# Forgetting-attention and block-attention branches, gated merge and output projection

A Trainium2 kernel in Tile, and a series of changes to it. Each change is traced through the code, then its result is given.

The kernel normalises a 512 by 1024 input and keeps it as high and low float32r parts, `Gh` and `Gl`, so that a projection takes three matmuls for each contraction tile, summed in PSUM. Weights stream through four `wr` slots under `pump`, which interleaves the DMA loads with the splits done in `prep`. The two attention branches transpose P blocks on TensorE, multiply them with `VT` and leave gated pairs `Y`, which `br_mm` projects. The gates and the output projection use seven half-size products over block sums and weight combinations instead of eight, with `st[1]` and `st[3]` collecting several products. Tile accesses are tracked so that every read waits for its write, slots of a tag pass on only after release, and `tc.issue_after` adds ordering on one engine.

## The inputs

The reference program's inputs, by name, type and shape:

~~~text
x: float32 [1, 512, 1024]
norm_g: float32 [1, 1024]
w_in: float32 [1, 1024, 6152]
b_f: float32 [1, 8]
b_gate: float32 [1, 2, 1024]
fox_q_g: float32 [1, 64]
fox_k_g: float32 [1, 64]
moba_q_g: float32 [1, 64]
moba_k_g: float32 [1, 64]
w_fox: float32 [1, 512, 1024]
w_moba: float32 [1, 512, 1024]
w_out: float32 [1, 1024, 1024]
~~~

## The kernel

This version passes the check below. Parts that the changes do not touch are left out, as marked.

~~~python
from contextlib import ExitStack
import concourse.bass as bass
import concourse.tile as tile
from concourse import mybir
from concourse._compat import with_exitstack
F32 = mybir.dt.float32
F32R = mybir.dt.float32r
AF = mybir.ActivationFunctionType
OP = mybir.AluOpType
AX = mybir.AxisListType
P = 128
S = 512
D = 1024
NT = S // P
KT = D // P
HD = 64
CW = 256
EPS = 1e-6
NEG = -3.0e38
WARM = 8
WR = 4
C_NG, C_BG, C_FQ, C_FK, C_MQ, C_MK, C_BF, C_GQ, C_GK, C_END = 0, 8, 24, 25, 26, 27, 28, 36, 52, 68
@with_exitstack
def fox_moba_kernel(ctx: ExitStack, tc, xT, x, w_in, w_fl, w_fox, w_moba, w_out, cst, rope, out):
    nc = tc.nc
    V, A, G, T = nc.vector, nc.scalar, nc.gpsimd, nc.tensor
    con = ctx.enter_context(tc.tile_pool(name="con", bufs=1))
    sb = ctx.enter_context(tc.tile_pool(name="sb", bufs=1))
    dr = ctx.enter_context(tc.tile_pool(name="dr", bufs=1, space=bass.MemoryType.DRAM))
    ps = ctx.enter_context(tc.tile_pool(name="ps", bufs=1, space=bass.MemoryType.PSUM))
    stage = {}
    def enter(name):
        if stage:
            stage.pop("guard").__exit__(None, None, None)
        stage["guard"] = tc.tile_pool(name=name, bufs=1, reuse_waits="tile")
        stage["pool"] = stage["guard"].__enter__()
    def t2(tag, bufs, name, shape=(P, 512), dt=F32):
        pool = stage["pool"] if tag in ("qs", "pt", "pc", "ys") else sb
        return pool.tile(list(shape), dt, name=name, tag=tag, bufs=bufs)
    def pst(tag, bufs, name):
        return ps.tile([P, 512], F32, name=name, tag=tag, bufs=bufs)
    def pj(name):
        return pst("pj", 2, name)
    def tp(name):
        return pst("tp", 3, name)
    XT, RAW = {}, {}
    def first_loads():
        def xt(eng, k):
            XT[k] = t2("y", 15, f"xt{k}")
            eng.dma_start(out=XT[k], in_=xT[:, k, :])
        def w(k0, k1):
            hf = k0 // 4
            if hf not in RAW:
                RAW[hf] = sb.tile([P, 4, CW], F32, name=f"wr_fqa{hf}", tag="wr", bufs=WR)
            nc.sync.dma_start(out=RAW[hf][:, k0 - 4 * hf:k1 - 4 * hf], in_=w_in[0, :, k0:k1, :])
# ... lines 56 to 66 left out
    cs = con.tile([P, C_END], F32, name="cs")
    rp = con.tile([P, NT, 32], F32, name="rp")
    wfl = con.tile([P, KT, 8], F32, name="wfl")
    def col(c, n=1):
        return cs[:, c:c + n]
    ident = con.tile([P, P], F32, name="ident")
    triU = con.tile([P, P], F32, name="triU")
    ones = con.tile([P, P], F32, name="ones")
    mask = con.tile([P, 512], F32, name="mask")
# ... lines 76 to 93 left out
    Gh = con.tile([P, KT, S], F32R, name="Gh")
    Gl = con.tile([P, KT, S], F32R, name="Gl")
    Z = {}
    def split_x(*ks):
        for k in ks:
            xt = XT[k]
            zh, zl = Z[k] = [stage["pool"].tile([P, S], F32R, name=f"Z{hl}{k}") for hl in "hl"]
            A.activation(zh, xt, AF.Copy, scale=col(C_NG + k))
            V.scalar_tensor_tensor(zl, xt, col(C_NG + k), zh.bitcast(F32), op0=OP.mult, op1=OP.subtract)
    chunks = {}
    def split(src, n, name, half=False):
        hi = sb.tile([P, 4, 264], F32R, name=f"wh_{name}", tag="wh", bufs=4)
        lo = sb.tile([P, 4, 264], F32R, name=f"wl_{name}", tag="wl", bufs=4)
        A.activation(hi[:, :, 0:n], src, AF.Copy)
        for eng, q in ((V, slice(0, 2)), (G, slice(2, 4))) if half else ((V, slice(0, 4)),):
            eng.tensor_tensor(out=lo[:, q, 0:n], in0=src[:, q], in1=hi[:, q, 0:n].bitcast(F32), op=OP.subtract)
        return hi, lo
    def load_fl(name, c0, hf):
        raw = sb.tile([P, 4, CW], F32, name=f"wr_{name}{hf}", tag="qk", bufs=4)
        nc.sync.dma_start(out=raw, in_=w_in[c0 // CW, :, 4 * hf:4 * hf + 4, :])
        hi, lo = split(raw, CW, f"{name}{hf}")
        f = wfl[:, 4 * hf:4 * hf + 4, :]
        A.activation(hi[:, :, CW:264], f, AF.Copy)
        V.tensor_tensor(out=lo[:, :, CW:264], in0=f, in1=hi[:, :, CW:264].bitcast(F32), op=OP.subtract)
        chunks.setdefault(name, []).append((hi, lo))
    def first_split(hf, between):
        raw = RAW[hf]
        hi = sb.tile([P, 4, 264], F32R, name=f"wh_fqa{hf}", tag="wh", bufs=4)
        lo = sb.tile([P, 4, 264], F32R, name=f"wl_fqa{hf}", tag="wl", bufs=4)
        for q, xs in enumerate(between):
# ... lines 124 to 126 left out
            else:
                A.activation(hi[:, k, :CW], raw[:, k], AF.Copy)
            V.tensor_tensor(out=lo[:, k, :CW], in0=raw[:, k], in1=hi[:, k, :CW].bitcast(F32), op=OP.subtract)
            split_x(*xs)
        chunks.setdefault("fqa", []).append((hi, lo))
    COLS = {}
    off = 0
    for nm in ("fq", "fk", "fv", "fz", "mq", "mk", "mv", "mz"):
        for hfn in ("a", "b"):
            COLS[nm + hfn] = off
            off += CW
    for nm in ("ga", "gb"):
        for i in range(4):
            COLS[f"{nm}{i}"] = off
            off += CW
    HALF = [False]
    loads, preps, first_prep = [], [], {}
    done = {"loads": 0, "preps": 0}
    def pump(i):
        while True:
            j = done["loads"]
            if j < len(loads) and (j < WR or loads[j - WR][1] < done["preps"]):
                loads[j][0]()
                done["loads"] += 1
            elif done["preps"] < len(preps) and done["preps"] <= i + 3:
                preps[done["preps"]]()
                done["preps"] += 1
            else:
                return
    def stream(name):
# ... lines 157 to 160 left out
        if name == "WO":
            group_o()
            return
        w, n, cnt = ((w_fox, int(name[2]), 1) if name[:2] == "wf" else (w_moba, int(name[2]), 1) if name[:2] == "wm"
                     else (w_in, COLS[name] // CW, 2))
        for hf in range(cnt):
            raw = {}
            def load(hf=hf, raw=raw):
                raw[0] = sb.tile([P, 4, CW], F32, name=f"wr_{name}{hf}", tag="wr", bufs=WR)
                nc.sync.dma_start(out=raw[0], in_=w[n, :, 4 * hf:4 * hf + 4, :])
            def prep(hf=hf, raw=raw):
                chunks.setdefault(name, []).append(split(raw[0], CW, f"{name}{hf}", HALF[0] and name[1] in "qkvz"))
            loads.append((load, len(preps)))
            preps.append(prep)
    ms2 = con.tile([P, NT, 2], F32, name="ms2")
    mm = con.tile([P, NT], F32, name="mm")
    r = con.tile([P, NT], F32, name="r")
    e2 = con.tile([P, NT], F32, name="e2")
    mh = con.tile([P, 8], F32, name="mh")
    def x_stats():
        G.memset(mh, -0.5)
        for t in range(NT):
            for hf in range(2):
                xt = t2("y", 15, f"x{t}{hf}")
                nc.sync.dma_start(out=xt, in_=x[t * P:(t + 1) * P, hf * 512:(hf + 1) * 512])
                j = t2("u", 4, "junk")
                A.activation(j, xt, AF.Square, accum_out=ms2[:, t, hf:hf + 1])
        V.tensor_add(mm, ms2[:, :, 0], ms2[:, :, 1])
        V.tensor_scalar(mm, mm, 1.0 / D, EPS, op0=OP.mult, op1=OP.add)
        V.tensor_scalar(e2, mm, EPS, None, op0=OP.mult)
        G.tensor_tensor(out=r, in0=mm, in1=mh[:, :NT], op=OP.pow)
    rbc = con.tile([P, S], F32, name="rbc")
    def norm_row():
        p = pst("lg", 2, "p_rbc")
        for t in range(NT):
            T.transpose(p[:, t * P:(t + 1) * P], r[:, t:t + 1].to_broadcast([P, P]), ident)
        A.activation(rbc, p, AF.Copy)
    def normalise(*ks):
        for k in ks:
            V.scalar_tensor_tensor(XT[k], XT[k], col(C_NG + k), rbc, op0=OP.mult, op1=OP.mult)
            A.activation(Gh[:, k, :], XT[k], AF.Copy)
            V.tensor_tensor(out=Gl[:, k, :], in0=XT[k], in1=Gh[:, k, :].bitcast(F32), op=OP.subtract)
    HT = S // 2
    S_dram = [dr.tile([4, P, 4, HT], F32, name=f"s_dram{hl}") for hl in "hl"]
    S_AT = {"S3": 0, "S2": 1, "S1": 2, "S4": 3}
    SB = []
    def make_sums(k):
        def tl(tag, dt=F32):
            return t2("y", 15, f"sum_{tag}", dt=dt)
        a, b = XT[k], XT[k + 4]
        out = []
        f0, f1 = tl("sf"), tl("sf")
        s3, s2, s1, s4 = f0[:, 0:HT], f0[:, HT:S], f1[:, 0:HT], f1[:, HT:S]
        for o, x, y, op in ((s3, a[:, 0:HT], a[:, HT:S], OP.subtract), (s1, a[:, HT:S], b[:, HT:S], OP.add),
                            (s2, s1, a[:, 0:HT], OP.subtract), (s4, b[:, 0:HT], s2, OP.subtract)):
            V.tensor_tensor(out=o, in0=x, in1=y, op=op)
        for i, f in enumerate((f0, f1)):
            hl = [tl("sh", F32R), tl("sl", F32R)]
            A.activation(hl[0], f, AF.Copy)
            V.tensor_tensor(out=hl[1], in0=f, in1=hl[0].bitcast(F32), op=OP.subtract)
            out.extend((d[2 * i:2 * i + 2, :, k, :].rearrange("s p t -> p s t"),
                        t.bitcast(F32).rearrange("p (s t) -> p s t", t=HT)) for d, t in zip(S_dram, hl))
        def store():
            for d, t in out:
                A.dma_start(out=d, in_=t)
        return store
    def load_sums():
        for i in range(4):
            SB.append([stage["pool"].tile([P, 4, HT], F32R, name=f"S{i}{hl}") for hl in "hl"])
            for d, t in zip(S_dram, SB[i]):
                nc.gpsimd.dma_start(out=t.bitcast(F32), in_=d[i])
    def left(what, k):
        if what[0] == "S":
            return [x[:, k] for x in SB[S_AT[what]]]
        t, kk = int(what[1]) - 1, 4 * (int(what[2]) - 1) + k
        return [x[:, kk, t * HT:(t + 1) * HT] for x in (Gh, Gl)]
    QN, VT = {}, {}
    xf = con.tile([P, NT, 8], F32, name="xf")
    def mm3(o, pairs, lo_first=False):
        n = len(pairs)
        for i, (a, b) in enumerate(pairs):
            T.matmul(o, a, b, start=(i == 0), stop=(i == n - 1))
    def unit_mm(p, name, t, hfs=(0, 1), first=True, last=True):
        n = 264 if name == "fka" else CW
        for hf in hfs:
            hi, lo = chunks[name][hf]
            for k in range(4):
                kk = 4 * hf + k
                st = slice(t * P, (t + 1) * P)
                T.matmul(p[:, :n], Gh[:, kk, st], hi[:, k, :n], start=(kk == 0), stop=False)
                T.matmul(p[:, :n], Gh[:, kk, st], lo[:, k, :n], start=False, stop=False)
                T.matmul(p[:, :n], Gl[:, kk, st], hi[:, k, :n], start=False, stop=(kk == KT - 1))
    def evac_qk(p, name, t):
        if name not in QN:
            QN[name] = sb.tile([P, NT, CW], F32, name=f"qn_{name}", tag="qk", bufs=4)
        A.activation(QN[name][:, t, :], p[:, :CW], AF.Copy)
        if name == "fka":
            V.scalar_tensor_tensor(xf[:, t, :], p[:, CW:264], r[:, t:t + 1], col(C_BF, 8),
                                   op0=OP.mult, op1=OP.add)
        if t % 2:
            norm_qk(name, slice(t - 1, t + 1))
            if name[0] == "m":
                do_rope(name, slice(t - 1, t + 1))
    def norm_qk(name, ts):
        qn = QN[name][:, ts, :]
        sq = t2("u", 4, "sq", (P, 2, CW))
        ss = sb.tile([P, 2, 4], F32, name="ss", tag="ss", bufs=4)
        ff = sb.tile([P, 2, 4], F32, name="ff", tag="ff", bufs=4)
        A.activation(sq, qn, AF.Square)
        V.tensor_reduce(out=ss, in_=sq.rearrange("p t (h d) -> p t h d", d=HD), axis=AX.X, op=OP.add)
        if name in ("fqa", "fka"):
            V.scalar_tensor_tensor(ss, ss, 1.0 / HD, e2[:, ts, None].to_broadcast([P, 2, 4]), op0=OP.mult, op1=OP.add)
        else:
            V.tensor_scalar(ss, ss, 1.0 / HD, EPS, op0=OP.mult, op1=OP.add)
        f2 = ff.rearrange("p t h -> p (t h)")
        G.tensor_tensor(out=f2, in0=ss.rearrange("p t h -> p (t h)"), in1=mh, op=OP.pow)
        q3 = qn.rearrange("p t (h d) -> p (t h) d", d=HD)
        G.tensor_tensor(out=q3, in0=q3, in1=f2[:, :, None].to_broadcast([P, 8, HD]), op=OP.mult)
    def evac_v(p, name, t):
        if name not in VT:
            VT[name] = sb.tile([P, NT, 4, P], F32R, name=f"v_{name}", tag="v", bufs=2)
        v = VT[name]
        pv = p[:, :CW].rearrange("p (h d) -> p h d", d=HD)
        A.activation(v[:, t, :, 0:HD], pv, AF.Copy)
        V.tensor_tensor(out=v[:, t, :, HD:P], in0=pv, in1=v[:, t, :, 0:HD].bitcast(F32), op=OP.subtract)
    CA = {}
    def rope_tables():
        nc.sync.dma_start(out=rp, in_=rope)
        for nm, c in (("mq", C_GQ), ("mk", C_GK)):
            tab = con.tile([P, NT, 32], F32, name=f"tab_{nm}")
            g = col(c, 16)
            G.tensor_tensor(out=tab[:, :, 0:16], in0=rp[:, :, 0:16],
                            in1=g[:, None, :].to_broadcast([P, NT, 16]), op=OP.mult)
            G.tensor_tensor(out=tab[:, :, 16:24], in0=rp[:, :, 16:24],
                            in1=g[:, None, 8:16].to_broadcast([P, NT, 8]), op=OP.mult)
            G.tensor_tensor(out=tab[:, :, 24:32], in0=rp[:, :, 24:32],
                            in1=g[:, None, 0:8].to_broadcast([P, NT, 8]), op=OP.mult)
            CA[nm] = tab
    def do_rope(name, ts):
        qn = QN[name][:, ts, :].rearrange("p t (h d) -> p t h d", d=HD)
        tab = CA[name[:2]]
        ra = stage["pool"].tile([P, 2, 4, 16], F32, name="ra", tag="ra", bufs=2)
        rb = stage["pool"].tile([P, 2, 4, 16], F32, name="rb", tag="rb", bufs=1)
# ... lines 304 to 322 left out
    def unit(name, t):
        def go():
            p = pj(f"pj_{name}{t}")
            unit_mm(p, name, t)
            if name[1] == "v":
                evac_v(p, name, t)
            else:
                evac_qk(p, name, t)
        return go
    def tr_mm(p, name, c):
        cc = slice(c * P, (c + 1) * P)
        for hf in range(2):
            hi, lo = chunks[name][hf]
            for k in range(4):
                kk = 4 * hf + k
                gh, gl = Z[kk] if name[0] == "f" else (Gh[:, kk, :], Gl[:, kk, :])
                T.matmul(p, hi[:, k, cc], gh, start=(kk == 0), stop=False)
                T.matmul(p, hi[:, k, cc], gl, start=False, stop=False)
                T.matmul(p, lo[:, k, cc], gh, start=False, stop=(kk == KT - 1))
    ZS = {}
    def unit_z(name, c):
        def go():
            p = (tp if name == "fzb" else pj)(f"pz_{name}{c}")
            tr_mm(p, name, c)
            z = t2("y", 15, f"zs_{name}{c}")
            s = t2("u", 4, "sg")
            if name[0] == "f":
                V.tensor_tensor(out=z, in0=p, in1=rbc, op=OP.mult)
                A.activation(s, z, AF.Tanh, scale=0.5)
                V.scalar_tensor_tensor(z, s, 1.0, z, op0=OP.add, op1=OP.mult)
            else:
                A.activation(s, p, AF.Tanh, scale=0.5)
                V.scalar_tensor_tensor(z, s, 1.0, p, op0=OP.add, op1=OP.mult)
            ZS[name[0], 2 * (name[2] == "b") + c] = z
        return go
    LR = con.tile([64, S], F32R, name="LR")
    KLt, Q2t = {}, {}
    def zero_kl():
        for o in range(2):
            Q2t[o] = stage["pool"].tile([P, S], F32R, name=f"Q2{o}")
        for b in range(2):
            for o in range(2):
                KLt.setdefault(o, []).append(stage["pool"].tile([P, S], F32R, name=f"KL{o}{b}"))
        for o in range(2):
            rows = slice(HD, P) if o == 0 else slice(0, HD)
            for tl in KLt[o] + [Q2t[o]]:
                G.memset(tl[rows, :].bitcast(F32), 0.0)
    FG = []
    def forget_exp():
        f2 = xf.rearrange("p t h -> p (t h)")
        FG.extend(stage["pool"].tile([P, NT * 8], F32, name=f"fg_{i}") for i in range(7))
        na, e = FG[:2]
        V.tensor_scalar(na, f2, -1.0, None, op0=OP.mult)
        V.tensor_tensor(out=na, in0=na, in1=f2, op=OP.min)
        A.activation(e, na, AF.Exp)
    def forget():
# ... lines 379 to 381 left out
        pre = stage["pool"].tile([P, NT, 8], F32, name="fg_pre")
# ... lines 383 to 399 left out
        c8 = stage["pool"].tile([P, NT, 8], F32, name="c8")
        ch = stage["pool"].tile([P, NT, 8], F32R, name="ch")
        cl = stage["pool"].tile([P, NT, 8], F32R, name="cl")
# ... lines 403 to 416 left out
    def moba_begin():
        for o in range(2):
            rows = slice(HD, HD + 32) if o == 0 else slice(0, 32)
            for tl in KLt[o]:
                G.memset(tl[rows, :].bitcast(F32), 0.0)
    Y = {}
    mkn = con.tile([P, 16, 4], F32, name="negm")
    rs = con.tile([P, 16, 4], F32, name="rsum")
    ri = con.tile([P, 16, 4], F32, name="rinv")
    R_dram = dr.tile([16, NT, P], F32, name="r_dram")
    def attn_group(br, half, gq, gk):
# ... lines 428 to 431 left out
        st = {}
        def Tr(pr):
            def go():
                pq, pk = tp("p_qT"), tp("p_kT")
                for t in range(NT):
                    T.transpose(pq[:, t * P:(t + 1) * P], qn[:, t, pr * P:(pr + 1) * P], ident)
                for t in range(NT):
                    T.transpose(pk[:, t * P:(t + 1) * P], kn[:, t, pr * P:(pr + 1) * P], ident)
                for o in range(2):
                    h = 2 * pr + o
                    me, ot = (slice(0, HD), slice(HD, P)) if o == 0 else (slice(HD, P), slice(0, HD))
                    qs = t2("qs", 4, "QS", dt=F32R)
                    kh = t2("qs", 4, "KH", dt=F32R)
                    kl = KLt[o][pr]
                    A.activation(qs[me, :], pq[me, :], AF.Copy, scale=gq[me, :])
                    V.scalar_tensor_tensor(qs[ot, :], pq[me, :], gq[me, :], qs[me, :].bitcast(F32),
                                           op0=OP.mult, op1=OP.subtract)
                    A.activation(kh[me, :], pk[me, :], AF.Copy, scale=gk[me, :])
                    nc.scalar.dma_start(out=kh[ot, :].bitcast(F32), in_=kh[me, :].bitcast(F32))
                    V.scalar_tensor_tensor(kl[me, :], pk[me, :], gk[me, :], kh[me, :].bitcast(F32),
                                           op0=OP.mult, op1=OP.subtract)
                    q2 = qs
                    if fox:
                        q2 = Q2t[o]
                        lr = slice(HD, HD + 4) if o == 0 else slice(0, 4)
                        hh = hb + h
                        nc.sync.dma_start(out=q2[lr, :].bitcast(F32), in_=LR[hh:32:8, :].bitcast(F32))
                        nc.sync.dma_start(out=kl[lr, :].bitcast(F32), in_=LR[32 + hh:64:8, :].bitcast(F32))
                        nc.scalar.dma_start(out=q2[me, :].bitcast(F32), in_=qs[me, :].bitcast(F32))
                    st[h] = (qs, kh, kl, q2)
            return go
        def Aa(h):
            def go():
                qs, kh, kl, q2 = st[h]
                hh = hb + h
                pts = []
                for i in range(NT):
                    n = P * (i + 1)
                    lg = pst("lg", 2, "lg")
                    qt = slice(i * P, (i + 1) * P)
                    T.matmul(lg[:, :n], qs[:, qt], kh[:, :n], start=True, stop=False)
                    T.matmul(lg[:, :n], q2[:, qt], kl[:, :n], start=False, stop=True)
                    pt = stage["pool"].tile([P, n], F32, name=f"p{i}", tag=f"p{i}", bufs=2)
                    V.tensor_tensor_reduce(pt, lg[:, :n], mask[:, 512 - n:512], -0.125, 3.0e38,
                                           op0=OP.add, op1=OP.min, accum_out=mkn[:, hh, i:i + 1])
                    A.activation(pt, pt, AF.Exp, bias=mkn[:, hh, i:i + 1], scale=-1.0,
                                 accum_out=rs[:, hh, i:i + 1])
                    pts.append(pt)
                st[h] = pts
                if h % 2:
                    inverse_sums(h // 2)
                elif h:
                    sums_in(0)
            return go
        def inverse_sums(pr):
            h0 = hb + 2 * pr
            V.reciprocal(ri[:, h0:h0 + 2, :], rs[:, h0:h0 + 2, :])
        def sums_out(pr):
            h0 = hb + 2 * pr
            p = tp("p_ri")
            T.transpose(p[:8, :P], ri[:, h0:h0 + 2, :].rearrange("p h t -> p (h t)"), ident)
            rt = sb.tile([8, P], F32, name="rinv_t", tag="rinv_t", bufs=1)
            A.activation(rt, p[:8, :P], AF.Copy, scale=0.5)
            A.dma_start(out=R_dram[h0:h0 + 2].rearrange("h t p -> (h t) p"), in_=rt)
        def sums_in(pr):
            if last and pr:
                return
            rb = st["r", pr] = stage["pool"].tile([P, S], F32, name="rinv_bc", tag="rinv_bc", bufs=1)
            for o in range(2):
                A.dma_start(out=rb[o * HD:(o + 1) * HD, :],
                            in_=R_dram[hb + 2 * pr + o].rearrange("t p -> (t p)").partition_broadcast(HD))
        def Bb(h):
            def go():
                pts, vt = st[h], VT[f"{br}v{half}"]
                o = h % 2
                pv = pst("pv", 1, "pv")
                def blk(dst, i, j):
                    T.transpose(dst, pts[i][:, j * P:(j + 1) * P], ident)
                def spl(p, n):
                    tag, w, bufs = ("pt", 512, 4) if n == 512 else ("pc", 256, 2)
                    hi = t2(tag, bufs, "pth", (P, w), F32R)
                    lo = t2(tag, bufs, "ptl", (P, w), F32R)
                    A.activation(hi[:, :n], p[:, :n], AF.Copy)
                    V.tensor_tensor(out=lo[:, :n], in0=p[:, :n], in1=hi[:, :n].bitcast(F32), op=OP.subtract)
                    return hi, lo
                def pvm(j, hl, c0, n, start, stop):
                    T.matmul(pv[:, P * j:P * j + n], vt[:, j, h, :], hl[0][:, c0:c0 + n], start=start, stop=False)
                    T.matmul(pv[:, P * j:P * j + n], vt[:, j, h, :], hl[1][:, c0:c0 + n], start=False, stop=stop)
                pa = tp("p_a")
                for i in range(4):
                    blk(pa[:, i * P:(i + 1) * P], i, 0)
                pb = tp("p_b")
                for i in range(1, 4):
                    blk(pb[:, (i - 1) * P:i * P], i, 1)
                blk(pb[:, 384:512], 3, 3)
                ha = spl(pa, 512)
                hbb = spl(pb, 512)
                pc = tp("p_cc")
                for i in range(2, 4):
                    blk(pc[:, (i - 2) * P:(i - 1) * P], i, 2)
                hc = spl(pc, 256)
                pvm(0, ha, 0, 512, True, False)
                pvm(1, hbb, 0, 384, False, False)
                pvm(3, hbb, 384, 128, False, False)
                pvm(2, hc, 0, 256, False, True)
                pr = h // 2
                if o == 0:
                    st["y", pr] = t2("u", 4, "ypair") if last and pr else t2("ys", 1, "ypair")
                y = st["y", pr]
                me, ot = (slice(0, HD), slice(HD, P)) if o == 0 else (slice(HD, P), slice(0, HD))
                sh = t2("u", 4, "ysh")
                A.activation(sh[me, :], pv[ot, :], AF.Copy)
                V.tensor_tensor(out=y[me, :], in0=pv[me, :], in1=sh[me, :], op=OP.add)
                if o == 0 and not (last and pr):
                    sums_out(pr)
                elif pr:
                    sums_in(1)
            return go
        def Yp(pr):
            def go():
                y = st["y", pr]
                gp = 2 * (half == "b") + pr
                yh = t2("y", 15, f"yh{br}{gp}", dt=F32R)
                yl = t2("y", 15, f"yl{br}{gp}", dt=F32R)
                if last and pr:
                    zr, rb = ZS[br, gp], pst("lg", 2, "p_rinv")
                    h0 = hb + 2 * pr
                    rw = t2("u", 4, "rinv_w")
                    for o in range(2):
                        G.tensor_scalar(rw.rearrange("p (t o d) -> p t o d", o=2, d=HD)[:, :, o, :],
                                        ri[:, h0 + o, :, None].to_broadcast([P, NT, HD]), 0.5, None, op0=OP.mult)
                    for t in range(NT):
                        T.transpose(rb[:, t * P:(t + 1) * P], rw[:, t * P:(t + 1) * P], ident)
                    V.tensor_tensor(out=zr, in0=zr, in1=rb, op=OP.mult)
                else:
                    zr = st["r", pr]
                    G.tensor_tensor(out=zr, in0=ZS[br, gp], in1=zr, op=OP.mult)
                V.tensor_tensor(out=y, in0=y, in1=zr, op=OP.mult)
                A.activation(yh, y, AF.Copy)
                V.tensor_tensor(out=yl, in0=y, in1=yh.bitcast(F32), op=OP.subtract)
                Y[br, gp] = (yh, yl)
            return go
        return ([Tr(0)], [Aa(0), Aa(1), Tr(1), Bb(0), Aa(2), Bb(1), Yp(0), Aa(3)], [Bb(2), Bb(3)], [Yp(1)])
    FS, MG = {}, {}
    def br_mm(p, name, br, c):
        hi, lo = chunks[name][0]
        cc = slice(c * P, (c + 1) * P)
        for k in range(4):
            yh, yl = Y[br, k]
            T.matmul(p, hi[:, k, cc], yh, start=(k == 0), stop=False)
            T.matmul(p, hi[:, k, cc], yl, start=False, stop=False)
            T.matmul(p, lo[:, k, cc], yh, start=False, stop=(k == 3))
    def unit_f(i, c):
        def go():
            j = 2 * i + c
            p = pj(f"pf{j}")
            br_mm(p, f"wf{i}", "f", c)
            if j == 0:
                f = sb.tile([P, 4, S], F32, name="f03", tag="v", bufs=2)
                FS[0], FS[1] = f[:, 0:2, :], f[:, 2:4, :]
            elif j in (4, 6):
                FS[j // 2] = sb.tile([P, 2, S], F32, name=f"f{j}", tag="qk", bufs=4)
            A.activation(FS[i][:, c, :], p, AF.Copy)
        return go
    SG = {}
    PRODUCTS = (("A11", 1), ("S3", 3), ("A12", 2), ("S2", 1), ("S1", 1), ("A22", 3), ("S4", 1))
    groups = {}
    def group(name):
        ga, i = name[1] == "A", int(name[2])
        wa, wb = (f"g{'a' if ga else 'b'}{i}", f"g{'a' if ga else 'b'}{i + 2}")
        st = {}
        R, B = {}, {}
        base = len(preps)
        def sub(o, a, b):
            V.tensor_tensor(out=o, in0=a, in1=b, op=OP.subtract)
        def load(key, nm, hf):
            def go():
                R[key] = sb.tile([P, 4, CW], F32, name=f"wr_{nm}{hf}", tag="wr", bufs=WR)
                nc.sync.dma_start(out=R[key], in_=w_in[COLS[nm] // CW, :, 4 * hf:4 * hf + 4, :])
            return go
        def prep(n):
            def go():
                if n == 1:
                    sub(R["11"], R["12"], R["11"])
                    sub(R["12"], R["22"], R["12"])
                elif n == 3:
                    sub(R["12"], R["22"], R["11"])
                elif n == 5:
                    sub(R["21"], R["21"], R["12"])
                key = ("11", "12", "21", "12", "11", "21", "22")[n]
                B[n] = split(R[key], CW, f"{name}{n}")
            return go
        for key, nm, hf, last in (("11", wa, 0, 4), ("12", wb, 0, 5), ("22", wb, 1, 6), ("21", wa, 1, 5)):
            loads.append((load(key, nm, hf), base + last))
        preps.extend(prep(n) for n in range(7))
        def product(n):
            what, b = PRODUCTS[n]
            if n < 3:
                st[b] = pst(("pj", "tp", "tp")[b - 1], (2, 3, 3)[b - 1], f"pb{b}_{name}")
            p = st[b]
            hi, lo = B[n]
            for c in range(2):
                o = p[:, c * HT:(c + 1) * HT]
                cc = slice(c * P, (c + 1) * P)
                for k in range(4):
                    lh, ll = left(what, k)
                    T.matmul(o, hi[:, k, cc], lh, start=(n < 3 and c == 0 and k == 0), stop=False,
                             skip_group_check=True)
                    T.matmul(o, hi[:, k, cc], ll, start=False, stop=False, skip_group_check=True)
                    T.matmul(o, lo[:, k, cc], lh, start=False, stop=(k == 3), skip_group_check=True)
        def two(a):
            return a.rearrange("p (c t) -> p c t", t=HT)
        def keep(n, b):
            st["e", n] = stage["pool"].tile([P, S], F32, name=f"e{n}_{name}", tag="e", bufs=3)
            A.activation(st["e", n], st[b], AF.Copy)
        def add(u, half, n, b):
            V.tensor_tensor(out=u[:, :, half * HT:(half + 1) * HT], in0=two(st[b]), in1=two(st["e", n]), op=OP.add)
        def evac(n):
            if n == 0:
                if ga or i == 0:
                    u = [sb.tile([P, 2, S], F32, name=f"u{name}{q}", tag="qk", bufs=4) for q in range(2)]
                else:
                    v4 = sb.tile([P, 4, S], F32, name=f"u{name}", tag="v", bufs=2)
                    u = [v4[:, 0:2, :], v4[:, 2:4, :]]
                st["u"] = u
                keep(1, 1)
            elif n == 1:
                keep(3, 3)
            elif n == 2:
                add(st["u"][0], 0, 1, 2)
            elif n == 3:
                keep(2, 1)
            elif n == 4:
                add(st["u"][1], 1, 3, 1)
            elif n == 5:
                add(st["u"][0], 1, 2, 3)
                finish(0)
            else:
                finish(1)
        def finish(q):
            u, j0 = st["u"][q], 2 * i + 4 * q
            bg = C_BG + (0 if ga else 8)
            for c in range(2):
                if q == 0:
                    A.activation(u[:, c, :], u[:, c, :], AF.Sigmoid, bias=col(bg + j0 + c))
                else:
                    A.activation(u[:, c, 0:HT], two(st[1])[:, c, :], AF.Sigmoid, bias=col(bg + j0 + c))
                    A.activation(u[:, c, HT:S], u[:, c, HT:S], AF.Sigmoid, bias=col(bg + j0 + c))
            if ga:
                f = FS[j0 // 2]
                V.tensor_tensor(out=f, in0=u, in1=f, op=OP.mult)
            else:
                SG[j0 // 2] = u
        def unit(n):
            def go():
                product(n)
                evac(n)
            return go
        groups[name] = [unit(n) for n in range(7)]
    def unit_m(i, c):
        def go():
            merge_a(i, c)
            merge_b(i, c)
        return go
    def merge_a(i, c):
        if True:
            j = 2 * i + c
            p = pj(f"pm{j}")
            br_mm(p, f"wm{i}", "m", c)
            u = SG[i][:, c, :]
            V.tensor_tensor(out=u, in0=p, in1=u, op=OP.mult)
            if i == 3:
                V.tensor_tensor(out=u, in0=u, in1=FS[i][:, c, :], op=OP.add)
            else:
                G.dma_start(out=u, in_=FS[i][:, c, :], accum_op=OP.add)
    def merge_b(i, c):
        if True:
            j = 2 * i + c
            u = SG[i][:, c, :]
            n = HT if j < 4 else S
            tiles = [stage["pool"].tile([P, S], F32R, name=f"mg{j}{q}", tag="mg", bufs=6) if i % 2
                     else t2("y", 15, f"mg{j}{q}", dt=F32R) for q in range(n // HT)]
            mh_, ml_ = (tiles[0][:, 0:HT], tiles[0][:, HT:S]) if j < 4 else tiles
            A.activation(mh_, u[:, 0:n], AF.Copy)
            V.tensor_tensor(out=ml_, in0=u[:, 0:n], in1=mh_.bitcast(F32), op=OP.subtract)
            MG[j] = (mh_, ml_)
    O_AT = {"S3": (0, HT), "S1": (0, 0), "S2": (4, 0), "S4": (4, HT)}
    def so(what, hl):
        k, c = O_AT[what]
        return (Gh, Gl)[hl][:, k:k + 4, c:c + HT]
    SF = {}
    def sum_o(m, what):
        a, b = SG[m], SG[m + 2]
        x, y, op = {"S1": (a[:, :, HT:S], b[:, :, HT:S], OP.add), "S2": (SF.get((m, "S1")), a[:, :, 0:HT], OP.subtract),
                    "S4": (b[:, :, 0:HT], SF.get((m, "S2")), OP.subtract),
                    "S3": (a[:, :, 0:HT], a[:, :, HT:S], OP.subtract)}[what]
        f = SF[m, what] = stage["pool"].tile([P, S], F32, name=f"so_{what}{m}", tag="sf", bufs=4).rearrange("p (k t) -> p k t", t=HT)
        V.tensor_tensor(out=f, in0=x, in1=y, op=op)
    def parts_o(m, what):
        f = SF[m, what]
        hi, lo = (so(what, q)[:, 2 * m:2 * m + 2, :] for q in range(2))
        A.activation(hi, f, AF.Copy)
        V.tensor_tensor(out=lo, in0=f, in1=hi.bitcast(F32), op=OP.subtract)
    O_PRODUCTS = (("A11", "11", 1), ("A12", "21", 2), ("S4", "22", 4), ("S3", "T3", 3), ("S2", "T2", 1),
                  ("S1", "T1", 1), ("A22", "T4", 3))
    def group_o():
        R, B, b, e = {}, {}, {}, {}
        base = len(preps)
        def src(key, c):
            k0, n0 = 4 * (int(key[0]) - 1) + 2 * c, 2 * (int(key[1]) - 1)
            return w_out[n0:n0 + 2, :, k0:k0 + 2, :].rearrange("n p k c -> p n (k c)")
        def wide(t):
            return t.rearrange("p a b -> p (a b)")[:, 0:1024]
        def dst(key, c):
            return wide(R[key, c]).rearrange("p (n k) -> p n k", n=2)
        def load(key, c, pool=sb):
            tag, bufs = ("wr", WR) if pool is sb else ("wx", 4)
            R[key, c] = pool.tile([P, 4, CW], F32, name=f"wr_o{key}{c}", tag=tag, bufs=bufs)
            nc.sync.dma_start(out=dst(key, c), in_=src(key, c))
        def minus(key, c, plus):
            A.activation(R[key, c], R[key, c], AF.Copy, scale=-1.0)
            G.dma_start(out=dst(key, c), in_=src(plus, c), accum_op=OP.add)
        def sub(key, c, x, y):
            V.tensor_tensor(out=wide(R[key, c]), in0=wide(R[x, c]), in1=wide(R[y, c]), op=OP.subtract)
        def prep(n, c):
            def go():
                key = ("11", "21", "22", "12", "22", "11", "21")[n]
                if (n, c) == (2, 0):
                    hi, lo = (stage["pool"].tile([P, 4, CW], F32R, name=f"w{q}_o{n}{c}") for q in "hl")
                else:
                    hi, lo = (sb.tile([P, 4, 264], F32R, name=f"w{q}_o{n}{c}", tag=f"w{q}", bufs=4) for q in "hl")
                A.activation(wide(hi), wide(R[key, c]), AF.Copy)
                V.tensor_tensor(out=wide(lo), in0=wide(R[key, c]), in1=wide(hi).bitcast(F32), op=OP.subtract)
                B[n, c] = [wide(t).rearrange("p (n k c) -> p n k c", n=2, c=CW) for t in (hi, lo)]
                if n == 0:
                    minus("11", c, "12")
            return go
        for key in ("11", "21"):
            for c in range(2):
                loads.append((lambda key=key, c=c: load(key, c), base + 13))
        groups["prep"] = lambda n, cs=(0, 1): [prep(n, c)() for c in cs]
        def late_loads():
            for key in ("22", "12"):
                for c in range(2):
                    load(key, c, stage["pool"])
            for c in range(2):
                minus("12", c, "22")
        def left_o(what, k, t):
            if what[0] == "S":
                return [so(what, q)[:, k, t * P:(t + 1) * P] for q in range(2)]
            t0 = HT * (int(what[1]) - 1) + t * P
            return [z[:, t0:t0 + P] for z in MG[4 * (int(what[2]) - 1) + k]]
        def product(n):
            what, _, at = O_PRODUCTS[n]
            new = at not in b
            if new:
                b[at] = [pst(tg, nb, f"po{at}{t}") for t, (tg, nb) in enumerate(
# ... lines 789 to 799 left out
        def keep(at, tq, cq):
            e[at] = sb.tile([P, 2, S], F32, name=f"eo{at}", tag="qk", bufs=4)
            for t in range(2):
                A.activation(e[at][:, t, :], b[at][t], AF.Copy)
                t0 = tq * HT + t * P
                G.dma_start(out=e[at][:, t, :], in_=x[t0:t0 + P, cq * 512:(cq + 1) * 512], accum_op=OP.add)
        def result(bb, ee, tq, cq, parts=1):
            for t in range(2):
                o = t2("u", 4, "ot")
                t0 = tq * HT + t * P
                n = 512 // (parts if t else 1)
                for c in range(0, 512, n):
                    V.tensor_tensor(out=o[:, c:c + n], in0=b[bb][t][:, c:c + n], in1=e[ee][:, t, c:c + n], op=OP.add)
                    eng = nc.scalar if c == 0 else nc.sync
                    eng.dma_start(out=out[t0:t0 + P, cq * 512 + c:cq * 512 + c + n], in_=o[:, c:c + n])
# ... lines 815 to 851 left out
    def filler(names):
        res = []
        for nm in names:
            for n, u in enumerate(units(nm)):
                def go(i=first_prep[nm] + (n if nm[0] == "G" else 0), u=u):
                    pump(i)
                    u()
                res.append(go)
        return res
    def last_on(engine):
        return next(i for i in reversed(nc.cur_bb.bb.instructions) if i.engine == engine)
    def inter(a, b):
        n, m = len(a), len(b)
        ia = ib = 0
        while ia < n or ib < m:
            if ib >= m or (ia < n and ia * m <= ib * n):
                a[ia]()
                ia += 1
            else:
                b[ib]()
                ib += 1
    def seq(names):
        for u in filler(names):
            u()
# ... lines 876 to 908 left out
        def following(n=n, nxt=nxt):
            br, half, cq, ck = plan[n + 1][:4]
            if n == 1:
                moba_begin()
            nxt.extend(attn_group(br, half, col(cq), col(ck)))
            nxt[0][0]()
# ... lines 915 to 919 left out
                def with_sums(u=fill[at], k=k, store=store):
                    u()
                    with tc.issue_after(last_on(mybir.EngineType.DVE)):
                        store.append(make_sums(k))
                def with_store(u=fill[at + 1], store=store):
                    u()
                    store[0]()
# ... lines 927 to 943 left out
    def behind():
        return tc.issue_after(last_on(mybir.EngineType.DVE))
# ... lines 946 to 999 left out
def _layout(inputs):
# ... lines 1001 to 1008 left out
    cst[:, C_FQ] = np.tile(a["fox_q_g"].reshape(HD), 2)
    cst[:, C_FK] = np.tile(a["fox_k_g"].reshape(HD), 2)
    for c, cg, nm in ((C_MQ, C_GQ, "moba_q_g"), (C_MK, C_GK, "moba_k_g")):
        g = a[nm].reshape(HD)
        cst[:, c] = np.tile(np.concatenate([np.ones(16, f), g[16:]]), 2)
# ... lines 1014 to 1020 left out
    def pack(w):
        k, n = w.shape[0] // P, w.shape[1] // CW
        return w.reshape(k, P, n, CW).transpose(2, 1, 0, 3)
# ... lines 1024 to 1030 left out
_OUTS = [((S, D), "float32")]
def kernel(**inputs):
# ... lines 1033 to 1039 left out
    for name, a in _layout(inputs).items():
        arrays[f"in_{name}_dram"] = a
        args.append(nc.dram_tensor(f"in_{name}_dram", a.shape, _mybir.dt.from_np(a.dtype), kind="ExternalInput").ap())
    for i, (shape, dtype) in enumerate(_OUTS):
        dt = _mybir.dt.from_np(_np.dtype(dtype))
        args.append(nc.dram_tensor(f"out_{i}_dram", shape, dt, kind="ExternalOutput").ap())
# ... lines 1046 to 1050 left out
~~~

## The check

Each version is built for the chip and then run in the instruction-level simulator with its race detector on. The run must end, and the outputs must be finite and agree with the reference within bounds. A version can fail by a data race (a PSUM bank conflict among them), a semaphore race, a deadlock, NaN or inf, wrong values, a read of memory that it has not written, or a refusal by the build. The simulator fills memory that was never written with NaN and refuses most reads of bytes that still belong to an earlier tile. Tile gives a tile its slot at its first write; tiles of one tag take their slots in the order in which the code first writes them, while other ready work may be reordered; a deadlock over slots is found when the kernel is built.

## Change 1, to the kernel above

~~~diff
--- before.py
+++ after.py
@@ -536,13 +536,13 @@
                 pvm(2, hc, 0, 256, False, True)
                 pr = h // 2
                 if o == 0:
-                    st["y", pr] = t2("u", 4, "ypair") if last and pr else t2("ys", 1, "ypair")
+                    st["y", pr] = t2("ys", 1, "ypair") if fox else t2("y", 15, "ypair")
                 y = st["y", pr]
                 me, ot = (slice(0, HD), slice(HD, P)) if o == 0 else (slice(HD, P), slice(0, HD))
                 sh = t2("u", 4, "ysh")
                 A.activation(sh[me, :], pv[ot, :], AF.Copy)
                 V.tensor_tensor(out=y[me, :], in0=pv[me, :], in1=sh[me, :], op=OP.add)
-                if o == 0 and not (last and pr):
+                if o == 0:
                     sums_out(pr)
                 elif pr:
                     sums_in(1)
@@ -675,8 +675,8 @@
                 if q == 0:
                     A.activation(u[:, c, :], u[:, c, :], AF.Sigmoid, bias=col(bg + j0 + c))
                 else:
-                    A.activation(u[:, c, 0:HT], two(st[1])[:, c, :], AF.Sigmoid, bias=col(bg + j0 + c))
-                    A.activation(u[:, c, HT:S], u[:, c, HT:S], AF.Sigmoid, bias=col(bg + j0 + c))
+                    A.activation(u[:, c, 0:HT], two(st[1])[:, c, :], AF.Sigmoid, bias=col(bg + j0 + c), scale=-1.0)
+                    A.activation(u[:, c, HT:S], u[:, c, HT:S], AF.Sigmoid, bias=col(bg + j0 + c), scale=-1.0)
             if ga:
                 f = FS[j0 // 2]
                 V.tensor_tensor(out=f, in0=u, in1=f, op=OP.mult)
@@ -700,10 +700,7 @@
             br_mm(p, f"wm{i}", "m", c)
             u = SG[i][:, c, :]
             V.tensor_tensor(out=u, in0=p, in1=u, op=OP.mult)
-            if i == 3:
-                V.tensor_tensor(out=u, in0=u, in1=FS[i][:, c, :], op=OP.add)
-            else:
-                G.dma_start(out=u, in_=FS[i][:, c, :], accum_op=OP.add)
+            V.tensor_tensor(out=u, in0=u, in1=FS[i][:, c, :], op=OP.add)
     def merge_b(i, c):
         if True:
             j = 2 * i + c
~~~

This change moves `ypair` to `ys` or `y` by branch, calls `sums_out(pr)` at every even head, adds `scale=-1.0` to the `finish(1)` sigmoids and adds `FS` on VectorE. Two things are to be checked: whether `st[1]` and `u[:, c, HT:S]` hold the negated gate sums at `finish(1)`, and whether the `y` ring always has a releasable slot when the moba `ypair` is first written.

Write A by token half and input half, B by input half and gate half. `prep` forms T1 = B12-B11, T3 = B22-B12 and T2 = B22-B12+B11; `make_sums` forms S1 = A21+A22, S2 = S1-A11, S4 = A12-S2. Bank `st[1]` ends as A11·B11+S2·T2+S1·T1+S4·B22. Its A11 terms sum to B12, its A12 term is B22, and A21 and A22 cancel, so it holds +(A11·B12+A12·B22). Adding S3·T3 in place of S4·B22 gives `u[:, c, HT:S]` = +(A21·B12+A22·B22). The Trainium skill, "ScalarE: Activation LUTs", gives func(scale·in+bias), so `scale=-1.0` yields sigmoid(bias-gate).

The moba `ypair` is first written in `Bb` at even `h` and last read in `Yp(pr)` by the subtraction into `yl`. A `y` slot passes on only after its earlier tile's accesses finish, so the ring sets when `ypair` is written, not its numbers. The inverted gates in `finish(1)` therefore reach `FS[2]`, `FS[3]`, `SG[2]` and `SG[3]`, and the output is wrong.

Verdict: it gives wrong values.

Result: the version gave wrong values.

~~~text
output 0 (1, 512, 1024): relative error 9.451e-01 (under 2e-2 is asked for); farthest at (0, 380, 240): -173.31967163085938 for 31.99378204345703
~~~

## Change 2, to the kernel above

~~~diff
--- before.py
+++ after.py
@@ -602,24 +602,27 @@
         st = {}
         R, B = {}, {}
         base = len(preps)
-        def sub(o, a, b):
-            V.tensor_tensor(out=o, in0=a, in1=b, op=OP.subtract)
+        def plus(o, a, b):
+            V.tensor_tensor(out=o, in0=a, in1=b, op=OP.add)
+        def rows(nm, hf):
+            return w_in[COLS[nm] // CW, :, 4 * hf:4 * hf + 4, :]
         def load(key, nm, hf):
             def go():
                 R[key] = sb.tile([P, 4, CW], F32, name=f"wr_{nm}{hf}", tag="wr", bufs=WR)
-                nc.sync.dma_start(out=R[key], in_=w_in[COLS[nm] // CW, :, 4 * hf:4 * hf + 4, :])
+                nc.sync.dma_start(out=R[key], in_=rows(nm, hf))
+                if key == "12":
+                    G.dma_start(out=R[key], in_=rows(wb, 1), accum_op=OP.add)
             return go
         def prep(n):
             def go():
-                if n == 1:
-                    sub(R["11"], R["12"], R["11"])
-                    sub(R["12"], R["22"], R["12"])
-                elif n == 3:
-                    sub(R["12"], R["22"], R["11"])
+                if n == 3:
+                    plus(R["12"], R["22"], R["11"])
                 elif n == 5:
-                    sub(R["21"], R["21"], R["12"])
+                    plus(R["21"], R["21"], R["12"])
                 key = ("11", "12", "21", "12", "11", "21", "22")[n]
                 B[n] = split(R[key], CW, f"{name}{n}")
+                if n == 0:
+                    G.dma_start(out=R["11"], in_=rows(wb, 0), accum_op=OP.add)
             return go
         for key, nm, hf, last in (("11", wa, 0, 4), ("12", wb, 0, 5), ("22", wb, 1, 6), ("21", wa, 1, 5)):
             loads.append((load(key, nm, hf), base + last))
~~~

This change forms the gate weight combinations in `group` by addition, two of them through accumulating DMAs into `R["12"]` and `R["11"]`. Two things are to be checked: whether the accumulate into `R["11"]` comes after `split` has read it and before `prep(3)` reads it, and whether the signs of the new combinations match the sums from `make_sums` and the sigmoids in `finish`.

`prep(0)` calls `split(R[key], CW, f"{name}{n}")` on `R["11"]` first, and its ScalarE and VectorE reads are recorded before the accumulating `G.dma_start` writes that tile. The write waits for both reads. `prep(3)` reads `R["11"]` in `plus` and `prep(4)` splits it, both recorded later, so both wait for the accumulate. The order holds.

With A by token and input half and B by input and gate half, the weights are now T3 = B12+B22, T1 = B11+B12, T2 = B11+B12+B22, and `R["21"]` = B21+T2. `make_sums` still gives S2 = A21+A22-A11 and S1 = A21+A22. At `evac(5)`, `u[0]` gets A11·B11+S2·T2+S3·T3+A22·(B21+T2). A11 cancels and A21 keeps B11, but A22 keeps B21+2·T2 where B21 belongs. At `evac(4)`, `u[1]` has A21·(2·B11+B12) where A21·B12 belongs. Two products that should cancel now add, and `finish` applies its sigmoids to wrong gate sums.

Verdict: it gives wrong values.

Result: the version gave wrong values.

~~~text
output 0 (1, 512, 1024): relative error 7.641e-01 (under 2e-2 is asked for); farthest at (0, 323, 239): -57.1491584777832 for 111.85604858398438
~~~

## Change 3, to the kernel above

~~~diff
--- before.py
+++ after.py
@@ -602,24 +602,27 @@
         st = {}
         R, B = {}, {}
         base = len(preps)
-        def sub(o, a, b):
-            V.tensor_tensor(out=o, in0=a, in1=b, op=OP.subtract)
+        def plus(o, a, b):
+            V.tensor_tensor(out=o, in0=a, in1=b, op=OP.add)
+        def rows(nm, hf):
+            return w_in[COLS[nm] // CW, :, 4 * hf:4 * hf + 4, :]
         def load(key, nm, hf):
             def go():
                 R[key] = sb.tile([P, 4, CW], F32, name=f"wr_{nm}{hf}", tag="wr", bufs=WR)
-                nc.sync.dma_start(out=R[key], in_=w_in[COLS[nm] // CW, :, 4 * hf:4 * hf + 4, :])
+                nc.sync.dma_start(out=R[key], in_=rows(nm, hf))
+                if key == "12":
+                    G.dma_start(out=R[key], in_=rows(wb, 1), accum_op=OP.add)
             return go
         def prep(n):
             def go():
-                if n == 1:
-                    sub(R["11"], R["12"], R["11"])
-                    sub(R["12"], R["22"], R["12"])
-                elif n == 3:
-                    sub(R["12"], R["22"], R["11"])
+                if n == 3:
+                    plus(R["12"], R["22"], R["11"])
                 elif n == 5:
-                    sub(R["21"], R["21"], R["12"])
+                    plus(R["21"], R["21"], R["12"])
                 key = ("11", "12", "21", "12", "11", "21", "22")[n]
                 B[n] = split(R[key], CW, f"{name}{n}")
+                if n == 0:
+                    G.dma_start(out=R["11"], in_=rows(wb, 0), accum_op=OP.add)
             return go
         for key, nm, hf, last in (("11", wa, 0, 4), ("12", wb, 0, 5), ("22", wb, 1, 6), ("21", wa, 1, 5)):
             loads.append((load(key, nm, hf), base + last))
@@ -675,8 +678,8 @@
                 if q == 0:
                     A.activation(u[:, c, :], u[:, c, :], AF.Sigmoid, bias=col(bg + j0 + c))
                 else:
-                    A.activation(u[:, c, 0:HT], two(st[1])[:, c, :], AF.Sigmoid, bias=col(bg + j0 + c))
-                    A.activation(u[:, c, HT:S], u[:, c, HT:S], AF.Sigmoid, bias=col(bg + j0 + c))
+                    A.activation(u[:, c, 0:HT], two(st[1])[:, c, :], AF.Sigmoid, bias=col(bg + j0 + c), scale=-1.0)
+                    A.activation(u[:, c, HT:S], u[:, c, HT:S], AF.Sigmoid, bias=col(bg + j0 + c), scale=-1.0)
             if ga:
                 f = FS[j0 // 2]
                 V.tensor_tensor(out=f, in0=u, in1=f, op=OP.mult)
@@ -700,10 +703,7 @@
             br_mm(p, f"wm{i}", "m", c)
             u = SG[i][:, c, :]
             V.tensor_tensor(out=u, in0=p, in1=u, op=OP.mult)
-            if i == 3:
-                V.tensor_tensor(out=u, in0=u, in1=FS[i][:, c, :], op=OP.add)
-            else:
-                G.dma_start(out=u, in_=FS[i][:, c, :], accum_op=OP.add)
+            V.tensor_tensor(out=u, in0=u, in1=FS[i][:, c, :], op=OP.add)
     def merge_b(i, c):
         if True:
             j = 2 * i + c
~~~

This change builds the gate weight combinations by addition and accumulating DMA, negates the `finish(1)` sigmoid inputs, and adds `FS` on VectorE in `merge_a`. Two things are to be checked: whether each `product(n)` pairs its weight combination with a sum from `make_sums` of matching sign, and whether the accumulates into `R["11"]` and `R["12"]` are ordered against the reads in `prep`.

`make_sums` still writes S3 = A11-A21, S1 = A21+A22, S2 = S1-A11 and S4 = A12-S2, with A by token and input half. The weights are now T3 = B12+B22, T1 = B11+B12, T2 = T1+B22, and `prep(5)` makes B21+T2. At `evac(5)`, `u[0]` receives A11·B11+S2·T2+S3·T3+A22·(B21+T2). A11 gives B11-T2+T3 = 0 and A21 gives T2-T3 = B11, but A22 gives B21+2·T2. `finish(0)` has no scale and takes this sum as the gate.

For the other half, `u[1]` at `evac(4)` has A21·(T2+T1-T3) = A21·(2·B11+B12). Negation turns that into -2·B11-B12, which is not B12, so `scale=-1.0` does not recover the gate.

The accumulate into `R["12"]` follows its plain load on the same tile, and `prep(1)` splits it later. The one into `R["11"]` follows the reads of `split` in `prep(0)` and precedes `prep(3)`. Both are ordered by tile accesses, so the data are steady and the algebra is wrong.

Verdict: it gives wrong values.

Result: the version gave wrong values.

~~~text
output 0 (1, 512, 1024): relative error 8.464e-01 (under 2e-2 is asked for); farthest at (0, 398, 585): 87.5419692993164 for -114.31744384765625
~~~

## Change 4, to the kernel above

~~~diff
--- before.py
+++ after.py
@@ -211,9 +211,10 @@
         out = []
         f0, f1 = tl("sf"), tl("sf")
         s3, s2, s1, s4 = f0[:, 0:HT], f0[:, HT:S], f1[:, 0:HT], f1[:, HT:S]
-        for o, x, y, op in ((s3, a[:, 0:HT], a[:, HT:S], OP.subtract), (s1, a[:, HT:S], b[:, HT:S], OP.add),
-                            (s2, s1, a[:, 0:HT], OP.subtract), (s4, b[:, 0:HT], s2, OP.subtract)):
-            V.tensor_tensor(out=o, in0=x, in1=y, op=op)
+        V.tensor_tensor(out=s3, in0=a[:, 0:HT], in1=a[:, HT:S], op=OP.subtract)
+        V.tensor_tensor(out=s1, in0=b[:, HT:S], in1=a[:, HT:S], op=OP.subtract)
+        V.scalar_tensor_tensor(s2, s1, -1.0, a[:, 0:HT], op0=OP.mult, op1=OP.subtract)
+        V.scalar_tensor_tensor(s4, s2, -1.0, b[:, 0:HT], op0=OP.mult, op1=OP.subtract)
         for i, f in enumerate((f0, f1)):
             hl = [tl("sh", F32R), tl("sl", F32R)]
             A.activation(hl[0], f, AF.Copy)
@@ -602,24 +603,27 @@
         st = {}
         R, B = {}, {}
         base = len(preps)
-        def sub(o, a, b):
-            V.tensor_tensor(out=o, in0=a, in1=b, op=OP.subtract)
+        def plus(o, a, b):
+            V.tensor_tensor(out=o, in0=a, in1=b, op=OP.add)
+        def rows(nm, hf):
+            return w_in[COLS[nm] // CW, :, 4 * hf:4 * hf + 4, :]
         def load(key, nm, hf):
             def go():
                 R[key] = sb.tile([P, 4, CW], F32, name=f"wr_{nm}{hf}", tag="wr", bufs=WR)
-                nc.sync.dma_start(out=R[key], in_=w_in[COLS[nm] // CW, :, 4 * hf:4 * hf + 4, :])
+                nc.sync.dma_start(out=R[key], in_=rows(nm, hf))
+                if key == "12":
+                    G.dma_start(out=R[key], in_=rows(wb, 1), accum_op=OP.add)
             return go
         def prep(n):
             def go():
-                if n == 1:
-                    sub(R["11"], R["12"], R["11"])
-                    sub(R["12"], R["22"], R["12"])
-                elif n == 3:
-                    sub(R["12"], R["22"], R["11"])
+                if n == 3:
+                    plus(R["12"], R["22"], R["11"])
                 elif n == 5:
-                    sub(R["21"], R["21"], R["12"])
+                    plus(R["21"], R["21"], R["12"])
                 key = ("11", "12", "21", "12", "11", "21", "22")[n]
                 B[n] = split(R[key], CW, f"{name}{n}")
+                if n == 0:
+                    G.dma_start(out=R["11"], in_=rows(wb, 0), accum_op=OP.add)
             return go
         for key, nm, hf, last in (("11", wa, 0, 4), ("12", wb, 0, 5), ("22", wb, 1, 6), ("21", wa, 1, 5)):
             loads.append((load(key, nm, hf), base + last))
@@ -675,8 +679,8 @@
                 if q == 0:
                     A.activation(u[:, c, :], u[:, c, :], AF.Sigmoid, bias=col(bg + j0 + c))
                 else:
-                    A.activation(u[:, c, 0:HT], two(st[1])[:, c, :], AF.Sigmoid, bias=col(bg + j0 + c))
-                    A.activation(u[:, c, HT:S], u[:, c, HT:S], AF.Sigmoid, bias=col(bg + j0 + c))
+                    A.activation(u[:, c, 0:HT], two(st[1])[:, c, :], AF.Sigmoid, bias=col(bg + j0 + c), scale=-1.0)
+                    A.activation(u[:, c, HT:S], u[:, c, HT:S], AF.Sigmoid, bias=col(bg + j0 + c), scale=-1.0)
             if ga:
                 f = FS[j0 // 2]
                 V.tensor_tensor(out=f, in0=u, in1=f, op=OP.mult)
@@ -700,10 +704,7 @@
             br_mm(p, f"wm{i}", "m", c)
             u = SG[i][:, c, :]
             V.tensor_tensor(out=u, in0=p, in1=u, op=OP.mult)
-            if i == 3:
-                V.tensor_tensor(out=u, in0=u, in1=FS[i][:, c, :], op=OP.add)
-            else:
-                G.dma_start(out=u, in_=FS[i][:, c, :], accum_op=OP.add)
+            V.tensor_tensor(out=u, in0=u, in1=FS[i][:, c, :], op=OP.add)
     def merge_b(i, c):
         if True:
             j = 2 * i + c
~~~

This change rewrites the sums in `make_sums`, builds the gate weight combinations by addition and accumulating DMA, negates the `finish(1)` sigmoid inputs, and adds `FS` on VectorE. Two things are to be checked: whether the seven products recombine to the first gate half unchanged and the second negated, and whether the accumulate into `R["11"]` falls between the `split` in `prep(0)` and the read in `prep(3)`.

With A by token and input half, `make_sums` now gives S3 = A11-A21, S1 = A22-A21, S2 = -S1-A11 and S4 = -S2-A12. The weights are T3 = B12+B22, T1 = B11+B12, T2 = T1+B22 and B21+T2. `u[0]` gets A11·B11+A12·B21, then A11·B11+S2·T2+S3·T3+A22·(B21+T2): A11 cancels, A21 keeps T2-T3 = B11 and A22 keeps B21. In `u[1]`, A21 has T2-T1-T3 = -B12 and A22 has T1-T2 = -B22. Bank `st[1]` ends with A11·(B11-T2+B22) = -A11·B12 and -A12·B22. So the first half is unchanged, the second is exactly negated, and `scale=-1.0` restores it.

`split` in `prep(0)` reads `R["11"]` before the accumulating DMA is recorded; `prep(3)` and `prep(4)` read it afterwards. The Trainium skill, "DMA: Bandwidth & Descriptors", allows accumulation from GpSimd and orders DMAs by completion waits, which tile tracking places. The `wr` slot of `R["11"]` is kept through prep `base + 4`. The accumulate into `R["12"]` follows the plain load of the same tile and precedes the split in `prep(1)`. The `FS` add on VectorE follows its product through `u`.

Verdict: it passes the check.

Result: the version passed the check.

## Change 5, on top of change 4

~~~diff
--- before.py
+++ after.py
@@ -679,8 +679,8 @@
                 if q == 0:
                     A.activation(u[:, c, :], u[:, c, :], AF.Sigmoid, bias=col(bg + j0 + c))
                 else:
-                    A.activation(u[:, c, 0:HT], two(st[1])[:, c, :], AF.Sigmoid, bias=col(bg + j0 + c), scale=-1.0)
-                    A.activation(u[:, c, HT:S], u[:, c, HT:S], AF.Sigmoid, bias=col(bg + j0 + c), scale=-1.0)
+                    A.activation(u[:, c, 0:HT], two(st[1])[:, c, :], AF.Sigmoid, bias=col(bg + j0 + c))
+                    A.activation(u[:, c, HT:S], u[:, c, HT:S], AF.Sigmoid, bias=col(bg + j0 + c))
             if ga:
                 f = FS[j0 // 2]
                 V.tensor_tensor(out=f, in0=u, in1=f, op=OP.mult)
~~~

This change removes `scale=-1.0` from the two sigmoid activations that `finish` issues for `q == 1`. Two things are to be checked: whether `two(st[1])` and `u[:, c, HT:S]` hold the gate sums with positive sign when `finish(1)` reads them, and whether the half that `finish(0)` reads has the sign that its own unscaled sigmoid expects.

In the version it starts from, S1 = A22-A21, S2 = A21-A22-A11 and S4 = A22-A21+A11-A12, with A by token and input half. The weights are T1 = B11+B12, T2 = B11+B12+B22 and T3 = B12+B22. Bank `st[1]` collects A11·B11, S2·T2, S1·T1 and S4·B22. A11 gets B11-T2+B22 = -B12, A12 gets -B22, and A21 and A22 cancel. `evac(4)` writes `u[:, c, HT:S]` as A11·B11+S2·T2+S1·T1+S3·T3, where A21 gets T2-T1-T3 = -B12 and A22 gets T1-T2 = -B22. Both regions hold the negated gate sum.

`finish(0)` reads A11·B11+A12·B21 in one half and A21·(T2-T3)+A22·(B21+T2-T2) = A21·B11+A22·B21 in the other. That is positive and its unscaled sigmoid is right.

With `scale` gone from the `q == 1` lines, `finish(1)` evaluates sigmoid(bias-gate) over all 512 tokens. The result multiplies `FS[2]` and `FS[3]` in the `ga` case and becomes `SG[2]` and `SG[3]` otherwise, so wrong gates enter every row of the merge.

Verdict: it gives wrong values.

Result: the version gave wrong values.

~~~text
output 0 (1, 512, 1024): relative error 9.451e-01 (under 2e-2 is asked for); farthest at (0, 380, 240): -173.31959533691406 for 31.99378204345703
~~~

## Change 6, to the kernel above

~~~diff
--- before.py
+++ after.py
@@ -700,10 +700,7 @@
             br_mm(p, f"wm{i}", "m", c)
             u = SG[i][:, c, :]
             V.tensor_tensor(out=u, in0=p, in1=u, op=OP.mult)
-            if i == 3:
-                V.tensor_tensor(out=u, in0=u, in1=FS[i][:, c, :], op=OP.add)
-            else:
-                G.dma_start(out=u, in_=FS[i][:, c, :], accum_op=OP.add)
+            V.tensor_tensor(out=u, in0=u, in1=FS[i][:, c, :], op=OP.add)
     def merge_b(i, c):
         if True:
             j = 2 * i + c
~~~

This change makes `merge_a` add `FS[i][:, c, :]` into `u` on VectorE for every `i`, replacing the accumulating GpSimd DMA used for `i` below 3. Two things are to be checked: whether the in-place add is ordered after the product into `u` and before the reads in `merge_b` and `sum_o`, and whether edges placed through `last_on` and `behind` still allow a schedule that completes.

`V.tensor_tensor(out=u, in0=p, in1=u, op=OP.mult)` writes `u`, and the new line reads `u` and `FS[i][:, c, :]` and writes `u` again at the same addresses. The Trainium skill, "VectorE: DVE Perf Modes", says that a read after a write on VectorE needs a wait; the tracked access to `u` supplies it. `FS[i]` was last written by `in0=u, in1=f` in `finish`, also a tracked write. `merge_b` reads `u` through `mh_` and `ml_`, and `sum_o` reads `SG[m]` and `SG[m + 2]`; the add is recorded where the DMA was, so the accesses that waited for the DMA now wait for the add. The sum is p·gate plus `FS`, the same two terms that the DMA accumulated.

`last_on` scans `nc.cur_bb.bb.instructions` backwards and returns an instruction already recorded. `tc.issue_after` then draws edges from newly traced instructions to that one. No call of `last_on` returns the add: VectorE instructions of `sum_o` or `prep` are recorded between it and each `behind()`, and the call in `with_sums` comes before any `merge_a`. The add's inputs come from the product just before it, also on VectorE, and from `FS[i]`, which `finish` wrote on VectorE in earlier code, so the add gains no wait that could close a circle. The add takes no tile, so slot counts stay unchanged.

Verdict: it passes the check.

Result: the version passed the check.
